# A change to a kernel

A Trainium2 kernel in Tile for eight cores. Each change is traced through the code before it is run; then its result is given, and at the end why.

## The inputs

From the reference program:

~~~python
D_MODEL = 1024
BATCH = 1
SEQ = 256
DEPTH = 2
N_A_LAYERS = DEPTH // 2
N_B_LAYERS = DEPTH - N_A_LAYERS
D_FF = 4 * D_MODEL
NORM_EPS = 1e-6
RWKV_HEAD = 64
RWKV_HEADS = D_MODEL // RWKV_HEAD
D_DECAY_LORA = 64
D_AAA_LORA = 64
D_GATE_LORA = 160
GN_EPS = 64e-5
NSA_HEADS = 16
NSA_GROUPS = 4
NSA_HPG = NSA_HEADS // NSA_GROUPS
HEAD_DIM = 64
CMP_LEN = 32
CMP_STRIDE = 16
CMP_RATIO = CMP_LEN // CMP_STRIDE
SLC_LEN = 64
SLC_RATIO = SLC_LEN // CMP_STRIDE
TOP_N = 16
WINDOW = 512
PHI_HIDDEN = 128
Q_BLOCK = 64
N_KV_SLOTS = 6
FORCED_SCORE = 1e4
NEG_INF = -1e30
kernel_name = 'hybrid_rwkv7_nsa_yoco'
~~~

## The kernel

This version passes the check below. Parts that the changes do not touch are left out, as marked.

~~~python
import math
from contextlib import ExitStack
import numpy as np
import ml_dtypes
import concourse.bass as bass
import concourse.tile as tile
from concourse import mybir
AF = mybir.ActivationFunctionType
ALU = mybir.AluOpType
AX = mybir.AxisListType
BF = mybir.dt.bfloat16
F32 = mybir.dt.float32
ET = mybir.EngineType
G8 = [list(range(8))]
ALL = ("core_a", "core_b", "hbm")
EPS = 1e-6
# ... lines 17 to 19 left out
def input_shard_spec():
    col = (None, None, ALL)
    vec = (None, ALL)
    return {
# ... lines 24 to 32 left out
        "rw_wb": col, "rw_ab": col, "rw_gb": col,
        "rw_rk": (None, ALL, None),
    }
def _constants():
# ... lines 37 to 40 left out
    blk = (s[:, None] // 8) == (s[None, :] // 8)
    parts = {}
    parts["ident"] = np.eye(128)
    parts["ones"] = np.full((128, 128), 1.0 / 1024)
    parts["blk"] = same * 1.0
# ... lines 46 to 48 left out
    parts["mdT"] = (same & lt & blk) * 1.0
    parts["mst"] = (same & lt) * 1.0
    parts["mof"] = (same & lt.T & ~blk) * 1.0
# ... lines 52 to 58 left out
    for k, v in parts.items():
        names[k] = (off, v.shape[1])
        off += v.shape[1]
        cols.append(v)
    return np.concatenate(cols, 1).astype(ml_dtypes.bfloat16), names
def bc(ap, axis, n):
    a = ap.unsqueeze(axis)
    shp = list(a.shape)
    shp[axis] = n
    return a.to_broadcast(shp)
def kernel(tc, ins, outs, dbg=None):
    nc = tc.nc
    V, S, P, T, SP = nc.vector, nc.scalar, nc.gpsimd, nc.tensor, nc.sync
    out = outs[0]
    def dump(name, ap):
# ... lines 74 to 80 stand in the diff
        def phase(name):
            stk.close()
            cur[0] = stk.enter_context(tc.sbuf_pool(name=name, bufs=1, reuse_waits="tile"))
        def st(shape, dt=BF, name=None, keep=False, tag=None, bufs=1):
            cnt[0] += 1
            kw = {"tag": tag, "bufs": bufs} if tag else {}
            return (sb if keep else cur[0]).tile(list(shape), dt, name=name or f"t{cnt[0]}", **kw)
        def ps(shape, dt=F32):
# ... lines 89 to 169 stand in the diff
        def rsq(o, i, e):
            S.activation(out=o, in_=i, func=AF.Ln, bias=e)
            S.activation(out=o, in_=o, func=AF.Exp, scale=-0.5)
        def rstd_of(src, eps=EPS):
            sq = st([128, 8, 32])
            S.activation(out=sq[:], in_=src, func=AF.Square)
            p = ps([128, 32])
            for j in range(8):
                T.matmul(p[:], K("ones"), sq[:, j, :], start=j == 0, stop=j == 7)
# ... lines 179 to 303 stand in the diff
        P.tensor_scalar(sK[:], ta[:], vh[:, 3:4], omk[:], ALU.mult, ALU.add)
        k2 = st([128, 4, 64], F32)
        V.tensor_tensor(k2[:].rearrange("p c t -> p (c t)"), kps[:], sK[:], ALU.mult)
        qq = st([128, 4, 64], F32)
        V.scalar_tensor_tensor(qq[:].rearrange("p c t -> p (c t)"), ta[:], 1.0,
                               E2[:].rearrange("p c t -> p (c t)"), ALU.add, ALU.mult)
# ... lines 310 to 313 left out
        for t_ in (bd, kd, kkd, vbd):
            P.memset(t_[:], 0.0)
# ... lines 316 to 322 left out
            V.scalar_tensor_tensor(half(bd, h), hp(kkn, h), -0.5, hp(qq, h), ALU.mult, ALU.mult)
        for h in range(2):
# ... lines 325 to 342 stand in the diff
        for c_ in range(4):
            T.matmul(pNT[:, c_, :], bd[:, c_, :], kkd[:, c_, :], start=True, stop=True)
# ... lines 345 to 348 left out
        ptk = ps([128, 4, 128], BF)
        for c_ in range(4):
            T.transpose(ptk[:, c_, :], kkd[:, c_, :], ident)
        ptv = ps([128, 4, 128], BF)
        for c_ in range(4):
            T.transpose(ptv[:, c_, :], vbd[:, c_, :], ident)
        def mask4(name):
            return bc(K(name), 1, 4)
# ... lines 357 to 362 left out
        for h in range(2):
            S.copy(out=hp(Vst, h), in_=half(ptv, h))
        for h in range(2):
            S.copy(out=F0[h * 64:(h + 1) * 64, :, 64:128], in_=half(ptk, h))
        VB = st([128, 4, 128], name="VB")
        S.copy(out=VB[:], in_=ptv[:])
        pNd = ps([128, 4, 128], BF)
        for c_ in range(4):
            T.transpose(pNd[:, c_, :], NTd[:, c_, :], ident)
        S.copy(out=Nd[:], in_=pNd[:])
# ... lines 373 to 377 left out
        def mm4(lhsT, rhs, add=None, dt=F32, n=128):
            p = ps([128, 4, n])
            for c_ in range(4):
                if add is not None:
                    T.matmul(p[:, c_, :], ident, add[:, c_, :], start=True, stop=False)
                T.matmul(p[:, c_, :], lhsT[:, c_, :], rhs[:, c_, :], start=add is None, stop=True)
            return p
        def ev2(p, n=128):
            o = st([128, 4, n], tag="ev", bufs=8)
            V.tensor_copy(o[:, 0:2, :], p[:, 0:2, :])
            S.copy(out=o[:, 2:4, :], in_=p[:, 2:4, :])
# ... lines 389 to 391 left out
        EN = ev2(mm4(NTd, Nof, Nof))
        F1 = ev2(mm4(NTd, F0, F0))
# ... lines 394 to 405 stand in the diff
        EE4T = ev2(mm4(EE2, EE2T))
        F5 = ev2(mm4(EE2T, F4, F4))
        ptb, ptd = ps([128, 4, 128], BF), ps([128, 4, 128], BF)
        for c_ in range(3):
            T.transpose(ptb[:, c_, :], bd[:, c_, :], ident)
            T.transpose(ptd[:, c_, :], kd[:, c_, :], ident)
        bdt, kdt = st([128, 3, 128], name="bdt"), st([128, 3, 128], name="kdt")
        S.copy(out=bdt[:], in_=ptb[:, 0:3, :])
        S.copy(out=kdt[:], in_=ptd[:, 0:3, :])
        pR = ps([128, 2, 4, 64])
        for i, src in enumerate((bd, kd)):
            for c_ in range(4):
                T.matmul(pR[:, i, c_, :], src[:, c_, :], rd[:, c_, :], start=True, stop=True)
        RT = st([128, 2, 4, 64], name="RT")
        V.tensor_tensor(RT[:].rearrange("p a c t -> p (a c) t"), pR[:].rearrange("p a c t -> p (a c) t"),
                        bc(K("minc"), 1, 8), ALU.mult)
# ... lines 422 to 425 left out
        P.memset(UB[:], 0.0)
        P.memset(XB[:], 0.0)
        for h in range(2):
            (V.tensor_copy, S.copy)[h](out=half(XB, h), in_=F6[h * 64:(h + 1) * 64, :, 64:128])
        V.tensor_copy(U0[:], F6[:, :, 0:64])
        for h in range(2):
            P.tensor_copy(half(UB, h), hp(U0, h))
        pT = ps([128, 2, 128])
        for i, c_ in enumerate((1, 2)):
            T.matmul(pT[:, i, :], ident, ident, start=True, stop=False)
            T.matmul(pT[:, i, :], XB[:, c_, :], bdt[:, c_, :], start=False, stop=True)
        TT = st([128, 2, 128], name="TT")
        S.copy(out=TT[:], in_=pT[:])
# ... lines 439 to 443 left out
        for c_ in range(3):
            T.matmul(pP[:, c_, :], ident, rd[:, c_ + 1, :], start=True, stop=False)
# ... lines 446 to 452 left out
        S.copy(out=PT[:], in_=pP[:])
        SB = st([128, 3, 128], name="SB")
        P.memset(SB[:], 0.0)
        for i in range(2):
            p = ps([128, 64])
            T.matmul(p[:], TT[:, i, :], Sst[i][:], start=True, stop=True)
            V.scalar_tensor_tensor(Sst[i + 1][:], p[:], E1[:, i + 1, 64:65], Hs[:, i, :], ALU.mult, ALU.add)
        for i in range(3):
            for h in range(2):
                P.tensor_copy(SB[h * 64:(h + 1) * 64, i, h * 64:(h + 1) * 64], hp(Sst[i], h))
        pg = ps([128, 256])
        T.matmul(pg[:], gb0[:], sg1[:], start=True, stop=False)
        T.matmul(pg[:], gb1[:], sg2[:], start=False, stop=True)
        pbo = ps([128, 256])
        T.matmul(pbo[:], K("blk"), rkk[:], start=True, stop=True)
        Pg = st([128, 256], F32)
        S.activation(out=Pg[:], in_=pg[:], func=AF.Copy, scale=vf[:, 4:5])
        Qg = st([128, 256], F32)
        V.tensor_tensor(Qg[:], pbo[:], vsb[:], ALU.mult)
        V.scalar_tensor_tensor(Qg[:], Qg[:], vf[:, 5:6], pg[:], ALU.add, ALU.mult)
# ... lines 473 to 479 left out
        S.copy(out=yb[:], in_=pY[:].rearrange("p c t -> p (c t)"))
        dump("y", yb[:])
        pc = ps([128, 256])
        T.matmul(pc[:], K("cen"), yb[:], start=True, stop=True)
        ysq = st([128, 256])
        S.activation(out=ysq[:], in_=pc[:], func=AF.Square)
        pv = ps([128, 256])
        T.matmul(pv[:], K("blk64"), ysq[:], start=True, stop=True)
        gr = st([128, 256], F32)
        rsq(gr[:], pv[:], epsc[:, 1:2])
        V.tensor_tensor(gr[:], gr[:], Pg[:], ALU.mult)
        V.tensor_tensor(gr[:], pc[:], gr[:], ALU.mult)
# ... lines 492 to 537 stand in the diff
            P.tensor_tensor(t_[:], mod[:, m, :], ng[:, g_, :], ALU.mult)
            gg[nm] = t_
        sca = {}
        for nm, m, g_ in (("m0", 2, ng[:, 2, :]), ("q", 5, ng[:, 4, :]), ("m1", 8, ng[:, 6, :]), ("kv", 11, kvg[:])):
            t_ = st([128, 8], F32)
            V.scalar_tensor_tensor(t_[:], mod[:, m, :], 1.0, g_, ALU.add, ALU.mult)
            sca[nm] = t_
        shb = {}
        for nm, m in (("m0", 1), ("q", 4), ("m1", 7), ("kv", 10)):
            t_ = st([128, 8])
            P.tensor_copy(t_[:], mod[:, m, :])
            shb[nm] = t_
        def fold_up(l, key):
            up = ups[l]
            pb = ps([128, 4])
            uv = up[:].rearrange("k j (p m) -> k j m p", m=4)
            for m in range(4):
                for j in range(8):
# ... lines 556 to 566 stand in the diff
        pb = ps([128, 5])
        brow = ps([1, 134])
        kv5 = kvw[:].rearrange("p j (s n) -> p j s n", s=6)
        for i, s_ in enumerate((0, 1, 2, 4)):
            for hf in range(2):
                for j in range(8):
                    T.matmul(pb[hf * 64:(hf + 1) * 64, i:i + 1], kv5[:, j, s_, :], shb["kv"][:, j:j + 1],
                             start=j == 0, stop=j == 7)
        for j in range(8):
            T.matmul(pb[:, 4:5], qw[:, j, 0:128], shb["q"][:, j:j + 1], start=j == 0, stop=j == 7)
        for (o, w_, sh_) in ((0, kv5[:, :, 3, :], "kv"), (64, kv5[:, :, 5, :], "kv"), (128, qw[:, :, 128:134], "q")):
# ... lines 578 to 582 left out
        bq8 = st([128, 1], F32)
        V.tensor_scalar(bq8[:], bkv[:, 4:5], 0.125, None, ALU.mult)
# ... lines 585 to 594 stand in the diff
            e.tensor_scalar(kvf[:, j, 256:512].rearrange("p (a b n) -> p a b n", a=2, b=2), src, a_kv, None, ALU.mult)
            e.tensor_scalar(vtf[:, j, 0:128].rearrange("p (a n) -> p a n", a=2), kv5[:, j, 3:6:2, :], a_kv, None, ALU.mult)
# ... lines 597 to 665 stand in the diff
                T.matmul(p[:], w[:, j, col:col + 128], xa[:, :, j, :], start=j == 0, stop=j == 7)
            return p[:].rearrange("p r t -> p (r t)")
        kc2 = st([128, 2, 256], name="kc2")
        for i in range(2):
            p = fproj(kvf, i * 128)
            S.activation(out=kc2[0:64, i, :], in_=p[0:64, :], func=AF.Identity, bias=bkv[0:64, i:i + 1])
            V.tensor_scalar(kc2[64:128, i, 0:255], p[64:128, 1:256], bkv[64:128, i:i + 1], None, ALU.add)
        qT = st([128, 256], name="qT")
        p = fproj(qf, 0)
        S.activation(out=qT[:], in_=p, func=AF.Identity, bias=bq8[:], scale=0.125)
        ksw = st([128, 2, 256], name="ksw")
        for i in range(2):
            p = fproj(kvf, 256 + i * 128)
            V.tensor_scalar(ksw[:, i, :], p, bkv[:, 2 + i:3 + i], None, ALU.add)
        xc = st([128, 8, 256], name="xc")
        for j in range(8):
            (V if j % 2 else P).tensor_copy(xc[:, j, :].rearrange("p (r t) -> p r t", t=32), xa[:, :, j, :])
        ones1 = st([1, 128], F32)
        P.memset(ones1[:], 1.0)
        vtok = st([128, 2, 128], name="vtok")
        gat = st([128, 2, 6], F32, "gat")
        for b in range(2):
            p = ps([128, 134])
            T.matmul(p[:], ones1[:], browb[:], start=True, stop=False)
# ... lines 690 to 697 stand in the diff
                T.matmul(pz[:, i, :], cw1[:, i, l, :], kc2[:, i, 2 * l:2 * l + 225:16], start=l == 0, stop=l == 15)
        uz = st([128, 2, 15], F32)
        V.tensor_tensor(uz[:], pz[:], bc(cbias[:], 2, 15), ALU.add)
        u3 = st([128, 2, 15], F32)
# ... lines 702 to 709 stand in the diff
        T.matmul(pk[:], cw2[:, 0:2, :].rearrange("p a n -> p (a n)"), gz[:, 0, :], start=True, stop=True)
        pvc = ps([15, 64])
        T.matmul(pvc[:], gz[:, 1, :], cw2[:, 2, :], start=True, stop=True)
# ... lines 713 to 715 left out
        S.copy(out=vcm[:], in_=pvc[:])
        pS = [[ps([128, 512]) for _ in range(2)] for _ in range(2)]
        for h in range(2):
            for br in range(2):
                p = pS[h][br]
                T.matmul(p[:, 0:128], ident, K("caus"), start=True, stop=False)
                T.matmul(p[:, 0:128], hp(qT, h)[:, 0:128], hp(ksw, h)[:, br, 0:128], start=False, stop=True)
                T.matmul(p[:, 128:256], hp(qT, h)[:, 128:256], hp(ksw, h)[:, br, 0:128], start=True, stop=True)
                T.matmul(p[:, 256:384], ident, K("caus"), start=True, stop=False)
# ... lines 725 to 728 left out
        for h in range(2):
            for br in range(2):
                for qb in range(2):
                    sl = slice(0, 128) if qb == 0 else slice(128, 384)
                    V.tensor_reduce(mx[:, h, br, qb:qb + 1], pS[h][br][:, sl], AX.X, ALU.max, negate=True)
                    S.activation(out=Pm[:, h, br, sl], in_=pS[h][br][:, sl], func=AF.Exp,
                                 bias=mx[:, h, br, qb:qb + 1], accum_out=sm[:, h, br, qb:qb + 1])
        V.tensor_scalar(sm[:], sm[:], 1e-30, None, ALU.max)
        V.reciprocal(sm[:], sm[:])
        gv = gat[:].rearrange("p b (h g) -> p h g b", g=3)
# ... lines 739 to 744 left out
        pC = [ps([128, 2, 15]) for _ in range(2)]
# ... lines 746 to 752 left out
        V.tensor_reduce(cmx[:], cs_[:], AX.X, ALU.max)
        V.tensor_tensor(cs_[:], cs_[:], bc(cmx[:], 3, 15), ALU.subtract)
        S.activation(out=cs_[:], in_=cs_[:], func=AF.Exp)
        cmk = bc(K("cm")[:, 0:30].rearrange("p (b n) -> p b n", b=2), 1, 2)
        V.tensor_tensor(cs_[:], cs_[:], cmk, ALU.mult)
        csm = st([128, 2, 2], F32)
        V.tensor_reduce(csm[:], cs_[:], AX.X, ALU.add)
        V.tensor_scalar(csm[:], csm[:], 1e-30, None, ALU.max)
        V.reciprocal(csm[:], csm[:])
        V.tensor_tensor(csm[:], csm[:], gv[:, :, 0, :], ALU.mult)
        Pc = st([128, 2, 2, 15])
        V.tensor_tensor(Pc[:], cs_[:], bc(csm[:], 3, 15), ALU.mult)
        PTt = st([128, 2, 2, 384], name="PTt")
        for h in range(2):
            for br in range(2):
                p = ps([128, 384], BF)
                for i in range(3):
                    T.transpose(p[:, i * 128:(i + 1) * 128], Pm[:, h, br, i * 128:(i + 1) * 128], ident)
                (V.tensor_copy, S.copy)[br](out=PTt[:, h, br, :], in_=p[:])
        pcT = ps([15, 2, 2, 128], BF)
        for h in range(2):
            for qb in range(2):
                T.transpose(pcT[:, h, qb, :], Pc[:, h, qb, :], ident)
# ... lines 776 to 789 left out
        oT1 = st([128, 256], name="oT1")
        V.tensor_copy(oT1[:], pO[:])
# ... lines 792 to 800 stand in the diff
        V.tensor_copy(xb[:], x4[:])
        pf = ps([32, 8, 128], BF)
        for j in range(8):
            T.transpose(pf[:, j, :], xb[:, j, :], ident)
# ... lines 805 to 807 left out
        S.copy(out=fv[:, 4:8, :], in_=pf[:, 4:8, :])
        fA = st([32, 8, 1024], name="fA")
        gather(fA[:], fin[:])
        SP.dma_start(out=out[0].rearrange("(r t) n -> t r n", t=32), in_=fA[:])
        stk.close()
~~~

## The check

Each version is built for the chip and then run in the instruction-level simulator with its race detector on. The run must end, and the outputs must be finite and agree with the reference within bounds. A version can fail by a data race, a semaphore race, a deadlock, NaN or inf, wrong values, a read of memory that it has not written, or a refusal by the build. The simulator fills memory that was never written with NaN and refuses most reads of bytes that still belong to an earlier tile. Tile gives a tile its slot at its first write; tiles of one tag take their slots in the order in which the code first writes them, while other ready work may be reordered; a deadlock over slots is found when the kernel is built.

## Change 1, to the kernel above

~~~diff
--- before.py
+++ after.py
@@ -74,7 +74,7 @@
         if dbg is not None and name in dbg:
             SP.dma_start(out=dbg[name][tuple(slice(None) for _ in ap.shape)], in_=ap)
     with tc.sbuf_pool(name="sb", bufs=1) as sb, tc.psum_pool(name="pp", bufs=1) as pp, \
-            tc.manual_schedule(engines={ET.PE, ET.SP}):
+            tc.manual_schedule(engines={ET.PE, ET.SP, ET.Activation}):
         cnt = [0]
         cur = [sb]
         stk = ExitStack()
@@ -89,81 +89,120 @@
             cnt[0] += 1
             return pp.tile(list(shape), dt, name=f"p{cnt[0]}", tag="ps", bufs=8)
         def load(t_ap, src):
-            SP.dma_start(out=t_ap, in_=src)
+            return SP.dma_start(out=t_ap, in_=src)
+        def gate(later, earlier):
+            tc.add_manual_dep(later.ins, earlier.ins.name,
+                              mybir.DependencyInfo(mybir.DependencyClass.Sync, mybir.DependencyReason.DATA),
+                              reason="load window")
         def gather(dst, src, pat="R p f -> S p R f", a2a=False):
             with tc.collective(replica_groups=G8, shared_outs=[dst], sems=1) as cc:
                 (r,) = cc.sems
                 kw = {"rearrange": pat} if a2a else {"repeat": pat}
                 inc = cc.remote_dma_broadcast_einops(dst, src, remote_sem=r, **kw)
                 cc.wait_inc(r, inc, acquire=[dst])
+                return cc.last_trigger
         A2A = "R p S f -> S p R f"
         carr, cn = _constants()
         cdram = nc.inline_tensor(carr, name="consts")
         cst = st([128, carr.shape[1]], name="cst")
         xF = st([128, 8, 32], F32, "xF")
-        abias = st([128, 12, 8], name="abias")
-        ng = st([128, 8, 8], name="ng")
+        prow = st([29, 1024], name="prow")
+        pv = st([128, 29, 8], F32, name="pv")
         wos, ups, downs = [], [], []
-        for l in range(1):
-            wo = st([128, 8, 1024], name=f"wo{l}")
-            up = st([128, 8, 512], name=f"up{l}")
-            dn = st([128, 4, 1024], name=f"dn{l}")
-            wos.append(wo); ups.append(up); downs.append(dn)
+        def big(l):
+            wos.append(st([128, 8, 1024], name=f"wo{l}"))
+            ups.append(st([128, 8, 512], name=f"up{l}"))
+            downs.append(st([128, 4, 1024], name=f"dn{l}"))
+        big(0)
+        big(1)
+        kvw = st([128, 8, 384], name="kvw")
+        qw = st([128, 8, 134], name="qw")
+        pos = st([16, 2, 128], name="pos")
+        cw1 = st([128, 2, 16, 128], name="cw1")
+        cw2 = st([128, 3, 64], name="cw2")
         oA = st([128, 8, 32], name="oA0")
         mod = st([128, 12, 8], F32, "mod")
         phase("phA")
         xt = st([32, 1024], name="xt")
         cT = st([128, 1], name="cT")
         adaA = st([128, 2048], name="adaA")
+        aw = ins["ada_w"]
         load(xt[:], ins["x"][0])
+        load(cst[:, 0:256], cdram[:, 0:256])
         load(cT[:], ins["c"].rearrange("o p -> p o"))
-        load(cst[:], cdram[:, :])
-        aw = ins["ada_w"]
         load(adaA[:], aw[0, :, 0:2048])
-        mu = st([128, 6, 8], name="mu")
-        load(abias[:], ins["ada_b"].rearrange("l (m p j) -> p (l m) j", p=128, j=8))
-        load(ng[:], ins["norm_g"].rearrange("l i (p j) -> p (l i) j", j=8))
-        load(mu[:], ins["rw_mu"].rearrange("o i (p j) -> p (o i) j", j=8))
-        lor = st([128, 8, 288], name="lor")
-        load(lor[:, :, 0:64], ins["rw_wa"][0].rearrange("(p j) n -> p j n", j=8))
-        load(lor[:, :, 64:128], ins["rw_aa"][0].rearrange("(p j) n -> p j n", j=8))
-        load(lor[:, :, 128:288], ins["rw_ga"][0].rearrange("(p j) n -> p j n", j=8))
+        load(prow[0:12, :], ins["ada_b"].rearrange("l (m n) -> (l m) n", n=1024))
+        load(prow[12:20, :], ins["norm_g"].rearrange("l i n -> (l i) n"))
+        load(prow[20:26, :], ins["rw_mu"][0])
+        load(prow[26:28, :], ins["kv_ada_b"].rearrange("(m n) -> m n", n=1024))
+        load(prow[28:29, :], ins["kv_norm_g"].rearrange("(o n) -> o n", o=1))
         rkv = st([128, 3, 8, 128], name="rkv")
-        for i, nm in enumerate(("rw_r", "rw_k", "rw_v")):
-            load(rkv[:, i], ins[nm][0].rearrange("(p j) n -> p j n", j=8))
+        lwa = st([128, 8, 64], name="lwa")
+        laa = st([128, 8, 64], name="laa")
+        lga = st([128, 8, 160], name="lga")
+        vrow = st([7, 128], name="vrow")
+        load(lwa[:], ins["rw_wa"][0].rearrange("(p j) n -> p j n", j=8))
+        load(laa[:], ins["rw_aa"][0].rearrange("(p j) n -> p j n", j=8))
+        load(rkv[:, 1], ins["rw_k"][0].rearrange("(p j) n -> p j n", j=8))
+        for i, nm in enumerate(("rw_w0", "rw_a0", "rw_kk", "rw_ka", "rw_lng", "rw_lnb")):
+            load(vrow[i:i + 1, :], ins[nm][:, :])
+        load(vrow[6:7, :], ins["rw_rk"].rearrange("o h k -> o (h k)"))
         wab = st([128, 128], name="wab")
-        load(wab[0:64, :], ins["rw_wb"][0])
-        load(wab[64:128, :], ins["rw_ab"][0])
         gb0 = st([128, 128], name="gb0")
         gb1 = st([32, 128], name="gb1")
-        load(gb0[:], ins["rw_gb"][0, 0:128])
-        load(gb1[:], ins["rw_gb"][0, 128:160])
-        vec = st([128, 7], name="vec")
-        for i, nm in enumerate(("rw_w0", "rw_a0", "rw_kk", "rw_ka", "rw_lng", "rw_lnb")):
-            load(vec[:, i:i + 1], ins[nm].rearrange("o p -> p o"))
-        load(vec[:, 6:7], ins["rw_rk"].rearrange("o h (k u) -> (o h k) u", u=1))
         adaB = st([128, 4096], name="adaB")
-        load(adaB[:], aw[0, :, 2048:6144])
         adaC = st([128, 6144], name="adaC")
-        load(adaC[:], aw[1, :, :])
         adaD = st([128, 2048], name="adaD")
-        load(adaD[:], ins["kv_ada_w"][:, :])
-        kvb = st([128, 2, 8], name="kvb")
-        kvg = st([128, 8], name="kvg", keep=True)
-        load(kvb[:], ins["kv_ada_b"].rearrange("(m p j) -> p m j", p=128, j=8))
-        load(kvg[:], ins["kv_norm_g"].rearrange("(p j) -> p j", j=8))
-        load(wos[0][:], ins["rw_o"][0].rearrange("(k p) n -> p k n", p=128))
-        load(ups[0][:], ins["mlp_up"][0].rearrange("(p j) n -> p j n", j=8))
-        load(downs[0][:], ins["mlp_down"][0].rearrange("(p m) n -> p m n", m=4))
+        def loads_1(dep):
+            gate(load(rkv[:, 0], ins["rw_r"][0].rearrange("(p j) n -> p j n", j=8)), dep)
+            load(wab[0:64, :], ins["rw_wb"][0])
+            load(wab[64:128, :], ins["rw_ab"][0])
+            load(rkv[:, 2], ins["rw_v"][0].rearrange("(p j) n -> p j n", j=8))
+            load(cst[:, 256:], cdram[:, 256:])
+            load(lga[:], ins["rw_ga"][0].rearrange("(p j) n -> p j n", j=8))
+            load(adaB[:, 0:2048], aw[0, :, 2048:4096])
+            load(adaB[:, 2048:4096], aw[0, :, 4096:6144])
+            for q in range(3):
+                load(adaC[:, q * 2048:(q + 1) * 2048], aw[1, :, q * 2048:(q + 1) * 2048])
+            load(adaD[:], ins["kv_ada_w"][:, :])
+            load(gb0[:], ins["rw_gb"][0, 0:128])
+            load(gb1[:], ins["rw_gb"][0, 128:160])
+        def ld_big(l, wname):
+            wsrc = (ins["rw_o"][0] if l == 0 else ins["nsa_wo"][0]).rearrange("(k p) n -> p k n", p=128)
+            out_ = [load(wos[l][:, 2 * q:2 * q + 2], wsrc[:, 2 * q:2 * q + 2]) for q in range(4)]
+            usrc = ins["mlp_up"][l].rearrange("(p j) n -> p j n", j=8)
+            out_ += [load(ups[l][:, 4 * q:4 * q + 4], usrc[:, 4 * q:4 * q + 4]) for q in range(2)]
+            dsrc = ins["mlp_down"][l].rearrange("(p m) n -> p m n", m=4)
+            out_ += [load(downs[l][:, 2 * q:2 * q + 2], dsrc[:, 2 * q:2 * q + 2]) for q in range(2)]
+            return out_
+        def loads_kv(dep):
+            pid = SP.partition_id()
+            kvsrc = ins["kv_w"].rearrange("(p j) (s n) -> p j s n", j=8, s=6)
+            for s_ in range(6):
+                i_ = load(kvw[:, :, s_ * 64:(s_ + 1) * 64], kvsrc[:, :, s_, bass.ds((pid // 2) * 64, 64)])
+                if s_ == 0:
+                    gate(i_, dep)
+            qsrc = ins["nsa_wqg"][0].rearrange("(p j) n -> p j n", j=8)
+            load(qw[:, :, 0:128], qsrc[:, :, bass.ds(pid * 128, 128)])
+            load(qw[:, :, 128:134], qsrc[:, :, bass.ds(pid * 6 + 1024, 6)])
+        def loads_cw(dep):
+            gate(load(pos[:, 0, :], ins["cmp_pos_k"].rearrange("(l o) d -> l (o d)", o=2)), dep)
+            load(pos[:, 1, :], ins["cmp_pos_v"].rearrange("(l o) d -> l (o d)", o=2))
+            load(cw1[:, 0], ins["cmp_k_w1"].rearrange("(l p) n -> p l n", p=128))
+            load(cw1[:, 1], ins["cmp_v_w1"].rearrange("(l p) n -> p l n", p=128))
+            load(cw2[:, 0, :], ins["cmp_k_w2"][:, :])
+            load(cw2[:, 1, :], ins["cmp_k_w2"][:, :])
+            load(cw2[:, 2, :], ins["cmp_v_w2"][:, :])
         def K(name, rows=128):
             o, n = cn[name]
             return cst[0:rows, o:o + n]
         ident = K("ident")
+        S.preload_act_table_set("natural_log_exp_and_others")
         psx = ps([128, 8, 32], BF)
         xv = xt[:].rearrange("t (p j) -> t j p", j=8)
         for j in range(8):
             T.transpose(psx[:, j, :], xv[:, j, :], ident[0:32, 0:32])
-        S.copy(out=xF[:], in_=psx[:])
+        V.tensor_copy(xF[:], psx[:])
         epsc = st([128, 3], F32, keep=True)
         for i, v_ in enumerate((EPS, GN_EPS, 15 * math.log(2.0))):
             P.memset(epsc[:, i:i + 1], v_)
@@ -179,125 +218,116 @@
             r = st([128, 32], F32)
             rsq(r[:], p[:], epsc[:, 0:1])
             return r
-        def normed(src, r):
-            o = st([128, 8, 32])
-            V.tensor_tensor(o[:], src, bc(r[:], 1, 8), ALU.mult)
-            return o
-        xn0 = normed(xF[:], rstd_of(xF[:]))
-        xnA = st([128, 8, 8, 32], name="xnA0")
-        gather(xnA[:].rearrange("p r j t -> p r (j t)"), xn0[:].rearrange("p j t -> p (j t)"))
         cth = st([128, 1], F32)
-        S.activation(out=cth[:], in_=cT[:], func=AF.Tanh, scale=0.5)
-        cs2 = st([128, 1], F32)
-        V.tensor_scalar(cs2[:], cth[:], 0.5, 0.5, ALU.mult, ALU.add)
+        S.activation(out=cth[:], in_=cT[:], func=AF.Exp, scale=-1.0)
+        V.tensor_scalar(cth[:], cth[:], 1.0, None, ALU.add)
+        V.reciprocal(cth[:], cth[:])
         csil = st([128, 1])
-        V.tensor_tensor(csil[:], cs2[:], cT[:], ALU.mult)
+        V.tensor_tensor(csil[:], cth[:], cT[:], ALU.mult)
         def ada(p, col, w, nm):
             wv = w.rearrange("k (m p j) -> k m j p", p=128, j=8)
             for m in range(nm):
                 for j in range(8):
                     T.matmul(p[:, col + m * 8 + j:col + m * 8 + j + 1], wv[:, m, j, :], csil[:],
                              start=True, stop=True)
+        mine = st([128, 288], name="mine")
+        r0 = rstd_of(xF[:])
+        V.tensor_tensor(mine[:, 0:256].rearrange("p (j t) -> p j t", t=32), xF[:], bc(r0[:], 1, 8), ALU.mult)
+        S.preload_act_table_set("exp_and_others")
         pa = ps([128, 16])
         ada(pa, 0, adaA[:], 2)
-        m1 = st([128, 16], F32)
-        V.tensor_copy(m1[:], pa[:])
-        m1A = st([128, 8, 16], F32)
-        gather(m1A[:], m1[:])
+        V.tensor_copy(mine[:, 256:288].bitcast(F32), pa[:])
+        xm = st([128, 8, 288], name="xm")
+        trg = gather(xm[:], mine[:])
+        loads_1(trg)
+        xnA = xm[:, :, 0:256].rearrange("p r (j t) -> p r j t", t=32)
+        m1A = xm[:, :, 256:288].bitcast(F32)
+        ppv = [ps([128, 4, 30], BF) for _ in range(2)]
+        prv = prow[:].rearrange("r (p j) -> r j p", j=8)
+        for j in range(8):
+            T.transpose(ppv[j // 4][:, j % 4, 0:29], prv[:, j, :], ident[0:29, 0:29])
+        for q in range(2):
+            V.tensor_copy(pv[:, :, 4 * q:4 * q + 4], ppv[q][:, :, 0:29].rearrange("p j r -> p r j"))
+        abias, ng, mu, kvb, kvg = pv[:, 0:12, :], pv[:, 12:20, :], pv[:, 20:26, :], pv[:, 26:28, :], pv[:, 28, :]
+        vf = st([128, 7], F32)
+        pvr = ps([128, 8], BF)
+        T.transpose(pvr[:, 0:7], vrow[:], ident[0:7, 0:7])
+        V.tensor_copy(vf[:], pvr[:, 0:7])
+        vh = st([128, 4], F32)
+        P.tensor_scalar(vh[:], vf[:, 0:4], 0.5, None, ALU.mult)
+        omk = st([128, 1], F32)
+        P.tensor_scalar(omk[:], vh[:, 3:4], -1.0, 1.0, ALU.mult, ALU.add)
+        wl1 = st([128, 8, 128], name="wl1")
+        wl2 = st([128, 8, 128], name="wl2")
+        W2 = st([128, 3, 8, 128], name="W2")
+        lg2 = st([128, 8, 160], name="lg2")
+        V.tensor_tensor(wl2[:, :, 0:64], lwa[:], bc(mu[:, 1, :], 2, 64), ALU.mult)
+        V.tensor_tensor(wl2[:, :, 64:128], laa[:], bc(mu[:, 4, :], 2, 64), ALU.mult)
+        S.copy(out=wl1[:, :, 0:64], in_=lwa[:])
+        S.copy(out=wl1[:, :, 64:128], in_=laa[:])
+        for j in range(8):
+            S.activation(out=W2[:, 1, j, :], in_=rkv[:, 1, j, :], func=AF.Copy, scale=mu[:, 2, j:j + 1])
+        V.tensor_tensor(W2[:, 0], rkv[:, 0], bc(mu[:, 0, :], 2, 128), ALU.mult)
+        P.tensor_tensor(W2[:, 2], rkv[:, 2], bc(mu[:, 3, :], 2, 128), ALU.mult)
+        P.tensor_tensor(lg2[:], lga[:], bc(mu[:, 5, :], 2, 160), ALU.mult)
         mod0 = st([128, 16], F32)
-        V.tensor_reduce(mod0[:], m1A[:].rearrange("p r c -> p c r"), AX.X, ALU.add)
+        V.tensor_reduce(mod0[:], m1A.rearrange("p r c -> p c r"), AX.X, ALU.add)
         V.tensor_tensor(mod0[:], mod0[:], abias[:, 0:2, :].rearrange("p m j -> p (m j)"), ALU.add)
         B0 = mod0[:, 0:8]
         A0 = st([128, 8], F32)
         V.scalar_tensor_tensor(A0[:], mod0[:, 8:16], 1.0, ng[:, 0, :], ALU.add, ALU.mult)
-        W1 = st([128, 3, 8, 128], name="W1")
-        W2 = st([128, 3, 8, 128], name="W2")
-        for i, mi in enumerate((0, 2, 3)):
-            e = P if i == 2 else V
-            e.tensor_tensor(W2[:, i], rkv[:, i], bc(mu[:, mi, :], 2, 128), ALU.mult)
-            e.tensor_tensor(W1[:, i], rkv[:, i], W2[:, i], ALU.subtract)
-        hown = st([128, 8, 32], F32)
-        V.tensor_tensor(hown[:], xn0[:], bc(A0[:], 2, 32), ALU.mult)
-        V.tensor_tensor(hown[:], hown[:], bc(B0, 2, 32), ALU.add)
         Hp = st([128, 8, 257], name="Hp")
+        Dp = st([128, 8, 256], name="Dp")
         V.memset(Hp[:, :, 0:1], 0.0)
-        mh, nh = [], []
-        for e, i in ((V, 1), (P, 4), (V, 5)):
-            a = st([128, 8, 32])
-            b = st([128, 8, 32])
-            e.tensor_tensor(a[:], hown[:], bc(mu[:, i, :], 2, 32), ALU.mult)
-            e.tensor_tensor(b[:], hown[:], a[:], ALU.subtract)
-            mh.append(a)
-            nh.append(b)
-        pl = ps([128, 4, 32])
-        pl2 = ps([32, 2, 32])
-        for u, src in ((0, nh), (1, mh)):
-            for (p, lo, hi, c0, i) in ((pl[0:64, u, :], 0, 64, 0, 0), (pl[64:128, u, :], 64, 128, 0, 1),
-                                       (pl[:, 2 + u, :], 128, 256, 0, 2), (pl2[:, u, :], 256, 288, 0, 2)):
-                for j in range(8):
-                    T.matmul(p, lor[:, j, lo:hi], src[i][:, j, :], start=j == 0, stop=j == 7)
-        lm = st([128, 6, 32])
-        P.memset(lm[:], 0.0)
-        S.copy(out=lm[:, 0:4, :], in_=pl[:])
-        V.tensor_copy(lm[0:32, 4:6, :], pl2[:])
-        lA = st([128, 8, 6, 32], name="lA")
-        gather(lA[:].rearrange("p r b t -> p r (b t)"), lm[:].rearrange("p b t -> p (b t)"))
         for j in range(8):
-            e = V if j % 2 == 0 else P
-            V.tensor_scalar(Hp[:, j, 1:257].rearrange("p (r t) -> p r t", t=32), xnA[:, :, j, :],
-                            A0[:, j:j + 1], B0[:, j:j + 1], ALU.mult, ALU.add)
-        def proj(i):
-            p = ps([128, 256])
+            hj = Hp[:, j, 1:257].rearrange("p (r t) -> p r t", t=32)
+            if j % 3 == 2:
+                S.activation(out=hj, in_=xnA[:, :, j, :], func=AF.Identity, bias=B0[:, j:j + 1], scale=A0[:, j:j + 1])
+            else:
+                V.tensor_scalar(hj, xnA[:, :, j, :], A0[:, j:j + 1], B0[:, j:j + 1], ALU.mult, ALU.add)
+        for j in range(0, 8, 2):
+            V.tensor_tensor(Dp[:, j:j + 2], Hp[:, j:j + 2, 0:256], Hp[:, j:j + 2, 1:257], ALU.subtract)
+        def proj(w1, w2, m=128):
+            p = ps([m, 256])
             for j in range(8):
-                T.matmul(p[:], W1[:, i, j, :], Hp[:, j, 1:257], start=j == 0, stop=False)
-                T.matmul(p[:], W2[:, i, j, :], Hp[:, j, 0:256], start=False, stop=j == 7)
+                T.matmul(p[:], w1[:, j], Hp[:, j, 1:257], start=j == 0, stop=False)
+            for j in range(8):
+                T.matmul(p[:], w2[:, j], Dp[:, j], start=False, stop=j == 7)
             return p
-        kps = proj(1)
-        rps = proj(0)
-        hid = st([128, 3, 256], name="hid")
-        for b in range(3):
-            e = V if b == 0 else P
-            rows = 32 if b == 2 else 128
-            hv = hid[0:rows, b, :].rearrange("p (r t) -> p r t", t=32)
-            p1, p2 = lA[0:rows, :, 2 * b, :], lA[0:rows, :, 2 * b + 1, :]
-            e.tensor_tensor(hv[:, :, 1:32], p1[:, :, 1:32], p2[:, :, 0:31], ALU.add)
-            e.tensor_tensor(hv[:, 1:8, 0:1], p1[:, 1:8, 0:1], p2[:, 0:7, 31:32], ALU.add)
-            e.tensor_copy(hv[:, 0:1, 0:1], p1[:, 0:1, 0:1])
+        pl = proj(wl1, wl2)
         thw = st([64, 256])
-        S.activation(out=thw[:], in_=hid[0:64, 0, :], func=AF.Tanh)
-        vf = st([128, 7], F32)
-        P.tensor_copy(vf[:], vec[:])
-        vh = st([128, 4], F32)
-        P.tensor_scalar(vh[:], vf[:, 0:4], 0.5, None, ALU.mult)
-        omk = st([128, 1], F32)
-        P.tensor_scalar(omk[:], vh[:, 3:4], -1.0, 1.0, ALU.mult, ALU.add)
+        S.activation(out=thw[:], in_=pl[0:64, :], func=AF.Tanh)
+        ha = st([128, 256])
+        V.tensor_copy(ha[64:128, :], pl[64:128, :])
+        kps = proj(rkv[:, 1], W2[:, 1])
         pzw = ps([128, 256])
         T.matmul(pzw[:], wab[0:64, :], thw[:], start=True, stop=True)
         pza = ps([128, 256])
-        T.matmul(pza[:], wab[64:128, :], hid[64:128, 0, :], start=True, stop=True)
-        vps = proj(2)
+        T.matmul(pza[:], wab[64:128, :], ha[64:128, :], start=True, stop=True)
         tw = st([128, 256], F32)
         S.activation(out=tw[:], in_=pzw[:], func=AF.Tanh, bias=vh[:, 0:1], scale=0.5)
         ta = st([128, 256], F32)
         S.activation(out=ta[:], in_=pza[:], func=AF.Tanh, bias=vh[:, 1:2], scale=0.5)
+        S.preload_act_table_set("natural_log_exp_and_others")
         onesf = st([128, 64], F32)
         P.memset(onesf[:], 1.0)
         csu = st([128, 4, 64], F32)
         for c_ in range(4):
             V.tensor_tensor_scan(csu[:, c_, :], onesf[:], tw[:, c_ * 64:(c_ + 1) * 64], 0.0, ALU.add, ALU.add)
+        ksq = st([128, 256])
+        S.activation(out=ksq[:], in_=kps[:], func=AF.Square, scale=vf[:, 2:3])
+        pss = ps([128, 256])
+        T.matmul(pss[:], K("blk"), ksq[:], start=True, stop=True)
+        rps = proj(rkv[:, 0], W2[:, 0])
+        rn = st([128, 256], F32)
+        V.tensor_scalar(rn[:], pss[:], 1e-24, None, ALU.max)
+        S.activation(out=rn[:], in_=rn[:], func=AF.Ln, scale=2.0 ** 30)
+        S.activation(out=rn[:], in_=rn[:], func=AF.Exp, scale=-0.5, bias=epsc[:, 2:3])
         E1 = st([128, 4, 65], F32)
         P.memset(E1[:, :, 0:1], 1.0)
         S.activation(out=E1[:, :, 1:65], in_=csu[:], func=AF.Exp, scale=-KAP)
         E2 = st([128, 4, 64], F32)
         S.activation(out=E2[:], in_=csu[:], func=AF.Exp, scale=KAP)
-        ksq = st([128, 256])
-        S.activation(out=ksq[:], in_=kps[:], func=AF.Square, scale=vf[:, 2:3])
-        pss = ps([128, 256])
-        T.matmul(pss[:], K("blk"), ksq[:], start=True, stop=True)
-        rn = st([128, 256], F32)
-        V.tensor_scalar(rn[:], pss[:], 1e-24, None, ALU.max)
-        S.activation(out=rn[:], in_=rn[:], func=AF.Ln, scale=2.0 ** 30)
-        S.activation(out=rn[:], in_=rn[:], func=AF.Exp, scale=-0.5, bias=epsc[:, 2:3])
         kkn = st([128, 4, 64], F32)
         V.scalar_tensor_tensor(kkn[:].rearrange("p c t -> p (c t)"), kps[:], vf[:, 2:3], rn[:], ALU.mult, ALU.mult)
         sK = st([128, 256], F32)
@@ -325,18 +355,12 @@
             (V, P)[h].tensor_tensor(half(kd, h), hp(k2, h), hp(E2, h), ALU.mult)
         rd = st([128, 4, 64], name="rd")
         V.tensor_tensor(rd[:], rps[:].rearrange("p (c t) -> p c t", t=64), E1[:, :, 1:65], ALU.mult)
+        vps = proj(rkv[:, 2], W2[:, 2])
         vpv = vps[:].rearrange("p (c t) -> p c t", t=64)
         for h in range(2):
             S.copy(out=half(vbd, h), in_=hp(vpv, h))
         vsb = st([128, 256], F32)
         S.copy(out=vsb[:], in_=vps[:])
-        sg1 = st([128, 256])
-        sg2 = st([32, 256])
-        tg = st([128, 2, 256], F32)
-        S.activation(out=tg[:, 0, :], in_=hid[:, 1, :], func=AF.Tanh, scale=0.5)
-        S.activation(out=tg[0:32, 1, :], in_=hid[0:32, 2, :], func=AF.Tanh, scale=0.5)
-        P.tensor_scalar(sg1[:], tg[:, 0, :], 0.5, 0.5, ALU.mult, ALU.add)
-        P.tensor_scalar(sg2[:], tg[0:32, 1, :], 0.5, 0.5, ALU.mult, ALU.add)
         rkk = st([128, 256])
         V.scalar_tensor_tensor(rkk[:], k2[:].rearrange("p c t -> p (c t)"), vf[:, 6:7], rps[:], ALU.mult, ALU.mult)
         pNT, pN, pAk = ps([128, 4, 128]), ps([128, 4, 128]), ps([128, 4, 128])
@@ -394,12 +418,37 @@
         N4T = ev2(mm4(N2, N2T))
         EN = ev2(mm4(N2T, EN, EN))
         F2 = ev2(mm4(N2T, F1, F1))
+        sg1 = st([128, 256])
+        sg2 = st([32, 256])
+        tg = st([128, 2, 256], F32)
+        pg1 = proj(lga[:, :, 0:128], lg2[:, :, 0:128])
+        pg2 = proj(lga[:, :, 128:160], lg2[:, :, 128:160], 32)
+        S.activation(out=tg[:, 0, :], in_=pg1[:], func=AF.Exp, scale=-1.0)
+        S.activation(out=tg[0:32, 1, :], in_=pg2[:], func=AF.Exp, scale=-1.0)
+        P.tensor_scalar(tg[:, 0, :], tg[:, 0, :], 1.0, None, ALU.add)
+        P.tensor_scalar(tg[0:32, 1, :], tg[0:32, 1, :], 1.0, None, ALU.add)
+        V.reciprocal(tg[:, 0, :], tg[:, 0, :])
+        V.reciprocal(tg[0:32, 1, :], tg[0:32, 1, :])
+        P.tensor_copy(sg1[:], tg[:, 0, :])
+        P.tensor_copy(sg2[:], tg[0:32, 1, :])
         EE = ev2(mm4(N4T, EN, EN))
         F3 = ev2(mm4(N4T, F2, F2))
         pet = ps([128, 4, 128], BF)
         for c_ in range(4):
             T.transpose(pet[:, c_, :], EE[:, c_, :], ident)
         EEt = ev2(pet)
+        pa2 = ps([128, 96])
+        ada(pa2, 0, adaB[:], 4)
+        ada(pa2, 32, adaC[:], 6)
+        ada(pa2, 80, adaD[:], 2)
+        m2 = st([128, 96], F32)
+        S.copy(out=m2[:], in_=pa2[:])
+        m2A = st([128, 8, 96], F32)
+        trg = gather(m2A[:], m2[:])
+        gate(ld_big(0, "rw_o")[0], trg)
+        V.tensor_reduce(mod[:].rearrange("p m j -> p (m j)"), m2A[:].rearrange("p r c -> p c r"), AX.X, ALU.add)
+        P.tensor_tensor(mod[:, 0:10, :], mod[:, 0:10, :], abias[:, 2:12, :], ALU.add)
+        P.tensor_tensor(mod[:, 10:12, :], mod[:, 10:12, :], kvb[:], ALU.add)
         EE2 = ev2(mm4(EEt, EE))
         EE2T = ev2(mm4(EE, EEt))
         F4 = ev2(mm4(EEt, F3, F3))
@@ -492,46 +541,8 @@
         oT = st([128, 256], name="oT")
         V.tensor_tensor(oT[:], gr[:], Qg[:], ALU.add)
         dump("oT", oT[:])
-        gather(oA[:], oT[:].rearrange("p (s t) -> p s t", t=32), A2A, True)
-        pa2 = ps([128, 96])
-        ada(pa2, 0, adaB[:], 4)
-        ada(pa2, 32, adaC[:], 6)
-        ada(pa2, 80, adaD[:], 2)
-        m2 = st([128, 96], F32)
-        S.copy(out=m2[:], in_=pa2[:])
-        m2A = st([128, 8, 96], F32)
-        gather(m2A[:], m2[:])
-        V.tensor_reduce(mod[:].rearrange("p m j -> p (m j)"), m2A[:].rearrange("p r c -> p c r"), AX.X, ALU.add)
-        P.tensor_tensor(mod[:, 0:10, :], mod[:, 0:10, :], abias[:, 2:12, :], ALU.add)
-        P.tensor_tensor(mod[:, 10:12, :], mod[:, 10:12, :], kvb[:], ALU.add)
+        loads_kv(gather(oA[:], oT[:].rearrange("p (s t) -> p s t", t=32), A2A, True))
         phase("phB")
-        for l in range(1, 2):
-            wo = st([128, 8, 1024], name=f"wo{l}")
-            up = st([128, 8, 512], name=f"up{l}")
-            dn = st([128, 4, 1024], name=f"dn{l}")
-            wos.append(wo); ups.append(up); downs.append(dn)
-        pid = SP.partition_id()
-        kvw = st([128, 8, 384], name="kvw")
-        kvsrc = ins["kv_w"].rearrange("(p j) (s n) -> p j s n", j=8, s=6)
-        for s_ in range(6):
-            load(kvw[:, :, s_ * 64:(s_ + 1) * 64], kvsrc[:, :, s_, bass.ds((pid // 2) * 64, 64)])
-        qw = st([128, 8, 134], name="qw")
-        qsrc = ins["nsa_wqg"][0].rearrange("(p j) n -> p j n", j=8)
-        load(qw[:, :, 0:128], qsrc[:, :, bass.ds(pid * 128, 128)])
-        load(qw[:, :, 128:134], qsrc[:, :, bass.ds(pid * 6 + 1024, 6)])
-        pos = st([16, 2, 128], name="pos")
-        load(pos[:, 0, :], ins["cmp_pos_k"].rearrange("(l o) d -> l (o d)", o=2))
-        load(pos[:, 1, :], ins["cmp_pos_v"].rearrange("(l o) d -> l (o d)", o=2))
-        cw1 = st([128, 2, 16, 128], name="cw1")
-        load(cw1[:, 0], ins["cmp_k_w1"].rearrange("(l p) n -> p l n", p=128))
-        load(cw1[:, 1], ins["cmp_v_w1"].rearrange("(l p) n -> p l n", p=128))
-        cw2 = st([128, 3, 64], name="cw2")
-        load(cw2[:, 0, :], ins["cmp_k_w2"][:, :])
-        load(cw2[:, 1, :], ins["cmp_k_w2"][:, :])
-        load(cw2[:, 2, :], ins["cmp_v_w2"][:, :])
-        load(wos[1][:], ins["nsa_wo"][0].rearrange("(k p) n -> p k n", p=128))
-        load(ups[1][:], ins["mlp_up"][1].rearrange("(p j) n -> p j n", j=8))
-        load(downs[1][:], ins["mlp_down"][1].rearrange("(p m) n -> p m n", m=4))
         gg = {}
         for nm, m, g_ in (("a0", 0, 1), ("m0", 3, 3), ("a1", 6, 5), ("m1", 9, 7)):
             t_ = st([128, 8], F32)
@@ -556,11 +567,65 @@
                     T.matmul(pb[:, m:m + 1], uv[:, j, m, :], shb[key][:, j:j + 1], start=j == 0, stop=j == 7)
             b = st([128, 4], F32)
             V.tensor_copy(b[:], pb[:])
+            return b
+        def wo_proj(l, oAll):
+            p = ps([128, 8, 32])
+            wv = wos[l][:].rearrange("k c (p j) -> k c j p", j=8)
             for j in range(8):
-                (V if j % 2 else P).tensor_scalar(up[:, j, :], up[:, j, :], sca[key][:, j:j + 1], None, ALU.mult)
-            return b
+                for k in range(8):
+                    T.matmul(p[:, j, :], wv[:, k, j, :], oAll[:, k, :], start=k == 0, stop=k == 7)
+            return p
+        def residual(yp, x, g):
+            t1 = st([128, 8, 32], F32)
+            V.tensor_tensor(t1[:], yp, bc(g[:], 2, 32), ALU.mult)
+            r = rstd_of(yp)
+            V.tensor_tensor(t1[:], t1[:], bc(r[:], 1, 8), ALU.mult)
+            xo = st([128, 8, 32], F32)
+            V.tensor_tensor(xo[:], x, t1[:], ALU.add)
+            return xo
+        def norm_gather(x, nm, key=None):
+            if key:
+                xs = st([128, 8, 32], F32)
+                V.tensor_tensor(xs[:], x[:], bc(sca[key][:], 2, 32), ALU.mult)
+            else:
+                xs = x
+            r = rstd_of(x[:])
+            xn = st([128, 8, 32])
+            V.tensor_tensor(xn[:], xs[:], bc(r[:], 1, 8), ALU.mult)
+            xa = st([128, 8, 8, 32], name=nm)
+            return xa, gather(xa[:].rearrange("p r j t -> p r (j t)"), xn[:].rearrange("p j t -> p (j t)"))
+        def mlp(l, xa, bup, mid=None):
+            uv = ups[l][:].rearrange("k j (p m) -> k j m p", m=4)
+            hs = st([128, 4, 256])
+            rl = st([128, 4, 256])
+            for m in range(4):
+                p = ps([128, 8, 32])
+                for j in range(8):
+                    T.matmul(p[:], uv[:, j, m, :], xa[:, :, j, :], start=j == 0, stop=j == 7)
+                S.activation(out=rl[:, m, :], in_=p[:].rearrange("p r t -> p (r t)"), func=AF.Relu, bias=bup[:, m:m + 1])
+                V.tensor_tensor(hs[:, m, :], rl[:, m, :], rl[:, m, :], ALU.mult)
+            if mid:
+                mid()
+            snd = st([128, 8, 8, 32])
+            dv = downs[l][:].rearrange("k m (p j) -> k m j p", j=8)
+            for jj in range(4):
+                p = ps([128, 2, 8, 32])
+                for u in range(2):
+                    for m in range(4):
+                        T.matmul(p[:, u], dv[:, m, jj * 2 + u, :], hs[:, m, :], start=m == 0, stop=m == 3)
+                for u in range(2):
+                    (V.tensor_copy, S.copy)[u](out=snd[:, :, jj * 2 + u, :], in_=p[:, u])
+            rc = st([128, 8, 256])
+            gather(rc[:], snd[:].rearrange("p s j t -> p s (j t)"), A2A, True)
+            p = ps([128, 8, 32])
+            for r in range(8):
+                T.matmul(p[:].rearrange("p j t -> p (j t)"), ident, rc[:, r, :], start=r == 0, stop=r == 7)
+            return p
+        yp = wo_proj(0, oA)
+        x1 = residual(yp[:], xF[:], gg["a0"])
+        xa, trg = norm_gather(x1, "xnA1", "m0")
+        loads_cw(trg)
         bup0 = fold_up(0, "m0")
-        bup1 = fold_up(1, "m1")
         kvf = st([128, 8, 512], name="kvf")
         vtf = st([128, 8, 134], name="vtf")
         qf = st([128, 8, 128], name="qf")
@@ -585,10 +650,8 @@
         browb = st([1, 134], F32)
         V.tensor_copy(browb[:], brow[:])
         for j in range(8):
-            e = V if j % 2 else P
+            e = V
             a_kv = sca["kv"][:, j:j + 1]
-            for q_, s_ in ((0, 0), (2, 2)):
-                pass
             src = bc(kv5[:, j, 0:2, :], 2, 2)
             e.tensor_scalar(kvf[:, j, 0:256].rearrange("p (a b n) -> p a b n", a=2, b=2), src, a_kv, None, ALU.mult)
             src = bc(kv5[:, j, 2:5:2, :], 2, 2)
@@ -597,69 +660,11 @@
             a_q = sca["q"][:, j:j + 1]
             e.tensor_scalar(vtf[:, j, 128:134], qw[:, j, 128:134], a_q, None, ALU.mult)
             e.tensor_scalar(qf[:, j, :], qw[:, j, 0:128], a_q, None, ALU.mult)
-        ppos = ps([128, 2, 16], BF)
-        for i in range(2):
-            T.transpose(ppos[:, i, :], pos[:, i, :], ident[0:16, 0:16])
-        posT = st([128, 2, 16])
-        V.tensor_copy(posT[:], ppos[:])
-        pcb = ps([128, 2])
-        for i in range(2):
-            for l in range(16):
-                T.matmul(pcb[:, i:i + 1], cw1[:, i, l, :], posT[:, i, l:l + 1], start=l == 0, stop=l == 15)
-        cbias = st([128, 2], F32)
-        V.tensor_copy(cbias[:], pcb[:])
-        def wo_proj(l, oAll):
-            p = ps([128, 8, 32])
-            wv = wos[l][:].rearrange("k c (p j) -> k c j p", j=8)
-            for j in range(8):
-                for k in range(8):
-                    T.matmul(p[:, j, :], wv[:, k, j, :], oAll[:, k, :], start=k == 0, stop=k == 7)
-            return p
-        def residual(yp, x, g):
-            t1 = st([128, 8, 32], F32)
-            V.tensor_tensor(t1[:], yp, bc(g[:], 2, 32), ALU.mult)
-            r = rstd_of(yp)
-            V.tensor_tensor(t1[:], t1[:], bc(r[:], 1, 8), ALU.mult)
-            xo = st([128, 8, 32], F32)
-            V.tensor_tensor(xo[:], x, t1[:], ALU.add)
-            return xo
-        def norm_gather(x, nm):
-            xn = normed(x[:], rstd_of(x[:]))
-            xa = st([128, 8, 8, 32], name=nm)
-            gather(xa[:].rearrange("p r j t -> p r (j t)"), xn[:].rearrange("p j t -> p (j t)"))
-            return xa
-        def mlp(l, xa, bup):
-            uv = ups[l][:].rearrange("k j (p m) -> k j m p", m=4)
-            hs = st([128, 4, 256])
-            rl = st([128, 4, 256])
-            for m in range(4):
-                p = ps([128, 8, 32])
-                for j in range(8):
-                    T.matmul(p[:], uv[:, j, m, :], xa[:, :, j, :], start=j == 0, stop=j == 7)
-                S.activation(out=rl[:, m, :], in_=p[:].rearrange("p r t -> p (r t)"), func=AF.Relu, bias=bup[:, m:m + 1])
-                V.tensor_tensor(hs[:, m, :], rl[:, m, :], rl[:, m, :], ALU.mult)
-            snd = st([128, 8, 8, 32])
-            dv = downs[l][:].rearrange("k m (p j) -> k m j p", j=8)
-            for jj in range(4):
-                p = ps([128, 2, 8, 32])
-                for u in range(2):
-                    for m in range(4):
-                        T.matmul(p[:, u], dv[:, m, jj * 2 + u, :], hs[:, m, :], start=m == 0, stop=m == 3)
-                for u in range(2):
-                    (V.tensor_copy, S.copy)[u](out=snd[:, :, jj * 2 + u, :], in_=p[:, u])
-            rc = st([128, 8, 256])
-            gather(rc[:], snd[:].rearrange("p s j t -> p s (j t)"), A2A, True)
-            p = ps([128, 8, 32])
-            for r in range(8):
-                T.matmul(p[:].rearrange("p j t -> p (j t)"), ident, rc[:, r, :], start=r == 0, stop=r == 7)
-            return p
-        yp = wo_proj(0, oA)
-        x1 = residual(yp[:], xF[:], gg["a0"])
-        xa = norm_gather(x1, "xnA1")
         yp = mlp(0, xa, bup0)
         x2 = residual(yp[:], x1[:], gg["m0"])
         dump("x2", x2[:])
-        xa = norm_gather(x2, "xnA2")
+        xa, trg = norm_gather(x2, "xnA2")
+        gate(ld_big(1, "nsa_wo")[0], trg)
         def fproj(w, col):
             p = ps([128, 8, 32])
             for j in range(8):
@@ -690,8 +695,20 @@
             for j in range(8):
                 T.matmul(p[:], xc[:, j, b * 128:(b + 1) * 128], vtf[:, j, :], start=False, stop=j == 7)
             V.tensor_copy(vtok[:, b, :], p[:, 0:128])
-            S.activation(out=gat[:, b, :], in_=p[:, 128:134], func=AF.Tanh, scale=0.5)
-        V.tensor_scalar(gat[:], gat[:], 0.5, 0.5, ALU.mult, ALU.add)
+            S.activation(out=gat[:, b, :], in_=p[:, 128:134], func=AF.Exp, scale=-1.0)
+        V.tensor_scalar(gat[:], gat[:], 1.0, None, ALU.add)
+        V.reciprocal(gat[:], gat[:])
+        ppos = ps([128, 2, 16], BF)
+        for i in range(2):
+            T.transpose(ppos[:, i, :], pos[:, i, :], ident[0:16, 0:16])
+        posT = st([128, 2, 16])
+        V.tensor_copy(posT[:], ppos[:])
+        pcb = ps([128, 2])
+        for i in range(2):
+            for l in range(16):
+                T.matmul(pcb[:, i:i + 1], cw1[:, i, l, :], posT[:, i, l:l + 1], start=l == 0, stop=l == 15)
+        cbias = st([128, 2], F32)
+        V.tensor_copy(cbias[:], pcb[:])
         pz = ps([128, 2, 15])
         for i in range(2):
             for l in range(16):
@@ -702,8 +719,9 @@
         V.tensor_tensor(u3[:], uz[:], uz[:], ALU.mult)
         V.tensor_scalar(u3[:], u3[:], 0.044715, 1.0, ALU.mult, ALU.add)
         V.tensor_tensor(u3[:], u3[:], uz[:], ALU.mult)
-        S.activation(out=u3[:], in_=u3[:], func=AF.Tanh, scale=math.sqrt(2.0 / math.pi))
-        V.tensor_scalar(u3[:], u3[:], 0.5, 0.5, ALU.mult, ALU.add)
+        S.activation(out=u3[:], in_=u3[:], func=AF.Exp, scale=-2.0 * math.sqrt(2.0 / math.pi))
+        V.tensor_scalar(u3[:], u3[:], 1.0, None, ALU.add)
+        V.reciprocal(u3[:], u3[:])
         gz = st([128, 2, 15])
         V.tensor_tensor(gz[:], u3[:], uz[:], ALU.mult)
         pk = ps([128, 15])
@@ -792,9 +810,10 @@
         dump("oT1", oT1[:])
         oA1 = st([128, 8, 32], name="oA1")
         gather(oA1[:], oT1[:].rearrange("p (s t) -> p s t", t=32), A2A, True)
+        bup1 = fold_up(1, "m1")
         yp = wo_proj(1, oA1)
         x3 = residual(yp[:], x2[:], gg["a1"])
-        xa = norm_gather(x3, "xnA3")
+        xa, _ = norm_gather(x3, "xnA3", "m1")
         yp = mlp(1, xa, bup1)
         x4 = residual(yp[:], x3[:], gg["m1"])
         xb = st([128, 8, 32])
~~~

### Trace

1. The hunks in order.
- Schedule: Activation joins PE and SP in written order.
- Helpers: `load` returns its instruction, `gate` adds a Sync edge, `gather` returns `cc.last_trigger`.
- Loads: vectors go into `prow` (29 rows) and `vrow` (7 rows). `big(1)`, `kvw`, `qw`, `pos`, `cw1`, `cw2` move to the kept pool. Weight loads become windows.
- Start: one `xm` gather replaces the xn, m1 and lora gathers.
- Projections use `Hp` and `Dp`. Sigmoids use Exp and reciprocal.
- The `sg1`/`sg2` block moves after `F2`. The m2 gather moves after `EEt`.
- `fold_up` stops scaling `up`; `norm_gather` takes a key. `bup1` and the `posT` work move later.

2. Is every row of `prow` written before its transpose? `ada_b` gives 2×6 = 12 rows (0–11), `norm_g` 2×4 = 8 (12–19), `rw_mu` 6 (20–25), `kv_ada_b` 2 (26–27), `kv_norm_g` 1 (28). The sum is 29. For j=0, `prv[:, 0, :]` is [29,128] and the output is `ppv[0][:, 0, 0:29]`; j=3 ends `ppv[0]`, and j=7 writes `ppv[1][:, 3, 0:29]`. The views `pv[:, 0:12]`, `12:20`, `20:26`, `26:28`, `28` match the rows.

3. An odd bf16 transpose count is a hazard: the Trainium skill's PSUM page says that 2-byte transposes write whole words and that an odd count zeroes the half-word after the last element. Here 29 elements start at j*60 bytes, a multiple of 4, and the zero falls in column 29 of a row of 30. The next row starts at column 30, untouched. `pvr` has 7 of 8 columns. The widths 30 and 8 absorb the extra write.

4. The name `pv` is later rebound to a PSUM tile in the group norm. Could `ng` or `kvg` then point wrongly? They are views made earlier by `abias, ng, mu, kvb, kvg = ...`, and rebinding a name leaves them alone. `kvg[:]` is [128,8] and `kvb[:]` is [128,2,8], as their users need. The tile is in the kept pool, since it precedes `phase("phA")`.

5. Constants: `cst[:, 0:256]` is loaded first. `ident` is columns 0–127 and `ones` is 128–255 by the order of `parts`. The first later constant is `K("blk")` for `pss`, after `loads_1` writes `cst[:, 256:]`. Its read therefore follows the write in the code and gets a dependency.

6. The packed gather: `mine` has 288 bf16 columns. The first 256 hold xn; `mine[:, 256:288].bitcast(F32)` is 16 fp32 at byte 512, aligned. In `xm` the row is 576 bytes, so the fp32 view has step 144 and offset 128 elements, both whole. Both writes of `mine` precede the gather. Low halves of fp32 seen as bf16 may look like NaN, but the transfer has no cast; whether the simulator inspects moved bf16 patterns is not shown. This stays a small risk.

7. Mixing algebra: the old form was (w − w·mu)·h + w·mu·prev. The new one is w·h + (w·mu)·(prev − h), with `Dp` = `Hp[:, j:j+2, 0:256]` minus `Hp[:, j:j+2, 1:257]`. The loop goes over j = 0, 2, 4, 6, so all eight are written. For the first token prev is the memset column 0. The mu indices are r 0, k 2, v 3, w 1, a 4, g 5, the same as before. `Hp` for j = 2 and 5 comes from ACT, the rest from Vector.

8. Projection operands: `rkv[:, 1][:, j]` is [128,128] and `lga[:, :, 128:160][:, j]` is [128,32], into `ps([32, 256])`. One group per tile runs: eight matmuls with start only at j=0, then eight with stop at j=7. The group is not interleaved with another. `ha` is read only at 64:128, which Vector writes; it matches `wab[64:128, :]` in start partition.

9. Sigmoids: 1/(1+exp(−c)) equals the old 0.5·tanh(c/2)+0.5. For GELU, 0.5·tanh(z)+0.5 equals 1/(1+exp(−2z)), and the scale is −2·sqrt(2/pi). `gat` and `tg` follow the same identity. Overflow needs an argument beyond about 88, which normalised data does not suggest. GpSimd touches only the SBUF copies of `tg`; ACT reads the PSUM.

10. MLP scale: previously `up` was multiplied by `sca[key]` after `pb` was taken. Now `xs` carries `sca["m0"]` or `sca["m1"]` and `up` stays raw, so the product and the bias agree. xnA2 has no key, and `kvf`, `qf`, `vtf` still carry their own scales. A double scale would arise if the tensor_scalar on `up` remained; the diff deletes it.

11. Can the gates form a cycle on SP? `loads_1` waits for the xm trigger, which needs `xt`, `cst[:, 0:256]`, `cT`, `adaA`, all ahead on SP. `ld_big(0)` waits for the m2 trigger, which needs `adaB`, `adaC`, `adaD` from `loads_1`. `loads_kv` waits for the oA trigger, needing `gb0`, `gb1`. `loads_cw` waits for xnA1, needing `wos[0]`. `ld_big(1)` waits for xnA2, needing `ups[0]`, `downs[0]`. `wos[1]` and `ups[1]` are read only at `fold_up(1)` and later. Every edge points backward in code order.

12. PSUM slots with ACT in order: in the new early part `pl`, `kps`, `pzw`, `pza`, `pss`, `rps` would give six even if all were held together. `vps` is taken after `rd`; then `pNT`, `pN`, `pAk` follow once `rps` and `vps` have their last readers. `pg1`, `pg2`, `pa2` are each read at once. Serial liveness stays at or below eight, so written order on PE and ACT has no backward wait. The "ev" sequence gains no tile.

13. SBUF in phase A deserves bytes. Kept: `xF` 1024, `prow` 2048, `pv` 928, two bigs 65536, `kvw` 6144, `qw` 2144, `pos` 512, `cw1` 8192, `cw2` 384, `oA` 512, `mod` 384, `epsc` 32 = 87840, plus `cst`. Phase A printed tiles through `adaD` are 42528; through `Dp` 69632; through `rkk` 87840. With the ev slots, `m2A`, the state tiles and the group norm it is about 121500, with several tiles inferred because their lines are left out. The sum is near 209300 plus `cst`, whose width is unseen but above 1200 columns (2400 bytes). The limit is about 208 KiB, about 212,800. The total lands just under, within a kilobyte or so of uncertainty. The deciding lines are left out, so a refusal is possible and not shown.

14. Phase B holds the same 87840 with fewer bytes of tiles, about 102500, and has room.

15. Weighing: no printed line gives wrong data, an unwritten read or a cycle. The remaining risks are phase A space first, then the packed fp32 bits inside a bf16 gather. The riskiest new access is `m1A = xm[:, :, 256:288].bitcast(F32)`, closed by the write `V.tensor_copy(mine[:, 256:288].bitcast(F32), pa[:])` ahead of the gather. The forecast is a pass.

Verdict before the run: it passes the check (chance of passing: 66 in 100).

### Result

The version produced NaN or inf.

~~~text
concourse.bass_interp.WorkerFailure: Worker process crashed during simulation: 1 (exit code 1)
Worker 1 raised bass_rust.NonfiniteError: mine_176 has 7 nan elements, 0.01898871527777778%
~~~

## Why change 1 failed

Another version passed the same check. Against the failing version (the hunks that bear on the fault; 4 others are left out):

~~~diff
--- before.py
+++ after.py
@@ -230,18 +231,18 @@
                 for j in range(8):
                     T.matmul(p[:, col + m * 8 + j:col + m * 8 + j + 1], wv[:, m, j, :], csil[:],
                              start=True, stop=True)
-        mine = st([128, 288], name="mine")
+        mine = st([128, 144], F32, name="mine")
         r0 = rstd_of(xF[:])
-        V.tensor_tensor(mine[:, 0:256].rearrange("p (j t) -> p j t", t=32), xF[:], bc(r0[:], 1, 8), ALU.mult)
+        V.tensor_tensor(mine[:, 0:128].bitcast(BF).rearrange("p (j t) -> p j t", t=32), xF[:], bc(r0[:], 1, 8), ALU.mult)
         S.preload_act_table_set("exp_and_others")
         pa = ps([128, 16])
         ada(pa, 0, adaA[:], 2)
-        V.tensor_copy(mine[:, 256:288].bitcast(F32), pa[:])
-        xm = st([128, 8, 288], name="xm")
+        V.tensor_copy(mine[:, 128:144], pa[:])
+        xm = st([128, 8, 144], F32, name="xm")
         trg = gather(xm[:], mine[:])
         loads_1(trg)
-        xnA = xm[:, :, 0:256].rearrange("p r (j t) -> p r j t", t=32)
-        m1A = xm[:, :, 256:288].bitcast(F32)
+        xnA = xm[:, :, 0:128].bitcast(BF).rearrange("p r (j t) -> p r j t", t=32)
+        m1A = xm[:, :, 128:144]
         ppv = [ps([128, 4, 30], BF) for _ in range(2)]
         prv = prow[:].rearrange("r (p j) -> r j p", j=8)
         for j in range(8):
~~~

The simulator tests most of what an instruction or a DMA reads for NaN in the dtype of the view it reads through. `mine = st([128, 288], name="mine")` is bf16 and `gather(xm[:], mine[:])` reads it with no bitcast, but `V.tensor_copy(mine[:, 256:288].bitcast(F32), pa[:])` stores 16 fp32 words per partition in it. Read as bf16, each word gives a high half, finite when the word is, and a low half of mantissa bits.

A low half looks like NaN when its eight exponent bits are ones and its seven mantissa bits are not all zero, about 1 in 258. With 128 × 16 = 2048 low halves, about 8 are expected. The message counts 7 of 128 × 288 = 36864, exactly its percentage. A real NaN in `csil` or in `r0` would have been met at an earlier read, by the matmul or the `tensor_tensor`, before the gather reads `mine`. Whether the check fired at the write or at the gather is not stated; likely the gather.

The repair declares `mine` and `xm` as F32 and bitcasts the other part to BF. A finite bf16 in the high half keeps the fp32 exponent from being all ones, so no pair can look like NaN. It changes the declared view, not the bytes. The passing kernel sent `m1` in its own F32 tile.

On a chip the gather, which has no cast, moves the same bytes, so only the checker objects.

The trace in hindsight. Step 6 reached the place and left it: "whether the simulator inspects moved bf16 patterns is not shown. This stays a small risk." The stated check lists "NaN or inf" among the failures without limiting it to the outputs, and the gather reads `mine[:]` as bf16. Counting 2048 low halves at about 1 in 258 per core, on eight cores, would have made a hit nearly certain if patterns are tested in the dtype of the view that reads them.

Step 15 then called the access closed by the order of `V.tensor_copy(mine[:, 256:288].bitcast(F32), pa[:])` before the gather. That order shows that the bytes are written, not how they read as bf16.

Step 9 also closed on an assumption: "normalised data does not suggest". `cT` is loaded straight from `ins["c"]` and no printed line normalises it. Step 13 left its space total open; the message shows that simulation began, so the build did not refuse.

To carry over. When a change packs fp32 words into a bf16 tile through `bitcast`, count the low halves that look like NaN wherever an instruction or a DMA reads them through a bf16 view, since this simulator tests most reads in the dtype of their view. An F32 tile holding finite bf16 pairs does not have the problem.
